# A change to a kernel

A Trainium2 kernel in raw Bass. Each change is traced through the code before it is run; then its result is given, and at the end why.

## The inputs

From the reference program:

~~~python
D_MODEL = 1024
BATCH = 1
SEQ = 256
DEPTH = 1
DEC_BATCH = 8
DEC_SEQ = 8
PAST_LEN = 2048
PAGE_SIZE = 128
SSD_D_INNER = D_MODEL
SSD_HEADDIM = 64
SSD_HEADS = SSD_D_INNER // SSD_HEADDIM
SSD_GROUPS = 2
SSD_STATE = 128
SSD_CONV = 4
SSD_CHUNK = 128
SSD_CONV_DIM = SSD_D_INNER + 2 * SSD_GROUPS * SSD_STATE
S5_WIDTH = D_MODEL
S5_GROUP = 16
S5_GROUPS = S5_WIDTH // S5_GROUP
S5_STATE = 64
IN_PROJ_SPLITS = (
    SSD_D_INNER,
    SSD_D_INNER + SSD_CONV_DIM,
    SSD_D_INNER + SSD_CONV_DIM + SSD_HEADS,
    SSD_D_INNER + SSD_CONV_DIM + SSD_HEADS + S5_WIDTH,
    SSD_D_INNER + SSD_CONV_DIM + SSD_HEADS + S5_WIDTH + D_MODEL,
)
IN_PROJ_DIM = SSD_D_INNER + SSD_CONV_DIM + SSD_HEADS + S5_WIDTH + 2 * D_MODEL
MEM_LEN = 256
MEM_HEADS = 4
MEM_HEAD_DIM = D_MODEL // MEM_HEADS
MOE_GROUPS = 4
MOE_EXPERTS_PER_GROUP = 8
MOE_TOP_K = 2
MOE_D_FF = D_MODEL // 2
NORM_EPS = 1e-6
kernel_name = 'hybrid_ssd_s5_memxattn_hmoe_step'
~~~

The reference program's inputs, by name, type and shape:

~~~text
x_prompt: float32 [1, 256, 1024]
x_sample: float32 [8, 8, 1024]
state_conv: float32 [1, 8, 3, 1536]
state_ssd: float32 [1, 8, 16, 64, 128]
state_s5_re: float32 [1, 8, 64, 64]
state_s5_im: float32 [1, 8, 64, 64]
cache_mem_k: float32 [1, 8, 256, 4, 256]
cache_mem_v: float32 [1, 8, 256, 4, 256]
mem_prompt: float32 [1, 256, 1024]
norm_mix_g: float32 [1, 1024]
w_in: float32 [1, 1024, 5648]
conv_w: float32 [1, 4, 1536]
conv_b: float32 [1, 1536]
ssd_dt_bias: float32 [1, 16]
ssd_a_log: float32 [1, 16]
ssd_d: float32 [1, 16]
ssd_norm_g: float32 [1, 1024]
w_ssd_branch: float32 [1, 1024, 1024]
s5_lambda_re: float32 [1, 64, 64]
s5_lambda_im: float32 [1, 64, 64]
s5_log_step: float32 [1, 64]
s5_b_re: float32 [1, 64, 64, 16]
s5_b_im: float32 [1, 64, 64, 16]
s5_c_re: float32 [1, 64, 16, 64]
s5_c_im: float32 [1, 64, 16, 64]
s5_d: float32 [1, 1024]
w_glu: float32 [1, 1024, 2048]
b_glu: float32 [1, 2048]
w_mix_out: float32 [1, 1024, 1024]
norm_mem_q_g: float32 [1, 1024]
norm_mem_kv_g: float32 [1, 1024]
w_mem_q: float32 [1, 1024, 1024]
w_mem_k: float32 [1, 1024, 1024]
w_mem_v: float32 [1, 1024, 1024]
w_mem_o: float32 [1, 1024, 1024]
norm_ffn_g: float32 [1, 1024]
w_router_group: float32 [1, 1024, 4]
b_router_group: float32 [1, 4]
w_router_expert: float32 [1, 1024, 32]
b_router_expert: float32 [1, 32]
w_exp_gate: float32 [1, 4, 8, 1024, 512]
w_exp_up: float32 [1, 4, 8, 1024, 512]
w_exp_down: float32 [1, 4, 8, 512, 1024]
norm_final_g: float32 [1024]
~~~

## The kernel

This version passes the check below. Parts that the changes do not touch are left out, as marked.

~~~python
from contextlib import ExitStack
import concourse.bass as bass
from concourse import mybir
F32 = mybir.dt.float32
F32R = mybir.dt.float32r
I32 = mybir.dt.int32
ACT = mybir.ActivationFunctionType
ALU = mybir.AluOpType
AX = mybir.AxisListType
P = 128
D = 1024
KT = D // P
NP, NS = 256, 64
T = NP + NS
NB, LS = 8, 8
ROWS = (128, 128, 64)
NC = 3
# ... lines 18 to 24 left out
NG, NE, TOPF = 4, 8, 512
EPS = 1e-6
TWO_PI = 6.283185307179586
PI = 3.1415925
BLK = 512
CH = 2048
RAW = 6
PAIR = 4
# ... lines 33 to 38 stand in the diff
COL = {"z": 0, "xbc": D, "dt": D + CD, "u5": D + CD + HEADS, "ga": D + CD + HEADS + D, "gb": D + CD + HEADS + 2 * D}
V_MIX, V_SSD, V_Q, V_KV, V_FFN, V_D5, V_GLU, V_CW, V_CB = 0, 8, 16, 24, 32, 40, 48, 64, 112
BLOCKS = (
    [(f"u5{i}", "w_in", COL["u5"] + BLK * i) for i in range(2)]
    + [(f"xbc{i}", "w_in", COL["xbc"] + BLK * i) for i in range(3)]
    + [(f"mk{i}", "w_mem_k", BLK * i) for i in range(2)]
    + [(f"mv{i}", "w_mem_v", BLK * i) for i in range(2)]
    + [(f"z{i}", "w_in", COL["z"] + BLK * i) for i in range(2)]
    + [(f"ga{i}", "w_in", COL["ga"] + BLK * i) for i in range(2)]
    + [(f"sb{i}", "w_ssd_branch", BLK * i) for i in range(2)]
    + [(f"gb{i}", "w_in", COL["gb"] + BLK * i) for i in range(2)]
    + [("gv0", "w_glu", 0), ("gg0", "w_glu", D), ("gv1", "w_glu", BLK), ("gg1", "w_glu", D + BLK)]
    + [(f"mx{i}", "w_mix_out", BLK * i) for i in range(2)]
    + [(f"q{i}", "w_mem_q", BLK * i) for i in range(2)]
    + [(f"o{i}", "w_mem_o", BLK * i) for i in range(2)]
)
BIDX = {b[0]: n for n, b in enumerate(BLOCKS)}
SPLIT0 = BIDX["z0"]
# ... lines 57 to 67 left out
def plan():
# ... lines 69 to 108 left out
    for b in range(NB):
# ... lines 110 to 113 left out
        j.append(f"sp{b}")
# ... lines 115 to 119 left out
PLAN = plan()
RB = 6
BANK = {job: (n % RB, n // RB) for n, job in enumerate(PLAN)}
assert len(BANK) == len(PLAN)
LAST = {f"{kind}{i}": f"{kind}{4 * i + 3}" for kind, n in (("u5", 2), ("xbc", 3), ("mk", 2)) for i in range(n)}
LAST.update({f"mv{i}": f"mv{2 * i + 1}" for i in range(2)})
SEMS = (
    "ld_par ld_x ld_mem ld_small ld_s5 ld_st0 ld_st1 ld_st2 ld_st3 ld_k0 ld_k1 ld_v0 ld_v1 ld_h ld_fin "
    "dve act pool consts rows ss var rs0 xn s5w s5c s5par bx cx inj "
# ... lines 129 to 135 stand in the diff
    ctx = ExitStack()
    with ctx:
        def sb(name, shape, dt=F32):
            return ctx.enter_context(nc.sbuf_tensor(name, shape, dt))
        def sem(name):
            return ctx.enter_context(nc.semaphore(name))
        ring_at = (nc.sbuf_base + 31) // 32 * 32
        ring = sb("ring", [P, RING * 4096])
        work_at = (nc.sbuf_base + 31) // 32 * 32
        work = sb("work", [P, 23820])
        def rounded(name, at, cols):
            return nc.alloc_sbuf_tensor_at(name, [P, cols], F32R, offset=at)
        usplit = rounded("usplit", ring_at + 4 * STAT_SLOTS * 4096, 4 * CH)
        ops = {at: rounded(f"ops{at}", work_at + 4 * at, KT * T) for at in (0, 2560, 9216, 13056, 15360, 15616, 18176)}
        wsplit = rounded("wsplit", ring_at, PAIR * 2 * CH)
        xsplit = rounded("xsplit", work_at + 4 * 9984, 2 * D)
        hsplit = rounded("hsplit", work_at + 4 * 14080, 4 * TOPF)
        slots = [ring[:, 4096 * i:4096 * (i + 1)] for i in range(RING)]
        def w(at, *dims):
            n = 1
            for d in dims:
                n *= d
            v = work[:, at:at + n]
            return view(v, dims)
        def r(at, *dims):
# ... lines 161 to 163 left out
            at += STAT_SLOTS * 4096
            return view(ring[:, at:at + n], dims)
# ... lines 166 to 174 left out
        before = sb("before", [P, P])
# ... lines 176 to 190 left out
        wr = sb("wr", [P, KT, NG + NG * NE])
        rbias = sb("rbias", [P, NG + NG * NE])
# ... lines 193 to 202 left out
        comb = sb("comb", [P, NC, NE])
        np_i = sb("np_i", [P, 1], I32)
        cg = sb("cg", [P, NG * NE])
        psum = [ctx.enter_context(nc.psum_tensor(f"bank{i}", [P, 512], F32)) for i in range(8)]
# ... lines 207 to 210 left out
        raw_in = [sem(f"raw_in{i}") for i in range(RAW)]
        def bank(job):
            return psum[BANK[job][0]]
        def got(eng, job):
            b, turn = BANK[job]
            eng.wait_ge(full[b], turn + 1)
        def done(eng, job):
            b, turn = BANK[job]
            eng.wait_ge(free[b], turn + 1)
# ... lines 220 to 224 left out
        def unit_of(name, half=0):
            return 2 * (BIDX[name] - SPLIT0) + half
        block = ctx.enter_context(nc.Block())
        xt = r(0, NC, D)
# ... lines 229 to 231 left out
        vm = w(7168, 2, D)
        xn = [w(5120, D), w(6144, D)]
        st_nat = w(7168, 2, 2, P)
        cv_nat = w(7680, CD)
        memraw = w(9216, 2, D)
        junk = w(11264, D)
# ... lines 238 to 267 left out
        kout = w(13056, 2, D)
        s5out = w(15104, 6, P)
        ncout = w(16128, CD)
        xdt = r(0, NC, D)
        wx = r(3072, NC, D)
# ... lines 273 to 275 left out
        s0T = r(11264, D)
        hl = r(8192, D)
# ... lines 278 to 295 left out
        h = w(20736, NC, D)
        uhi = [usplit[:, 2 * CH * i:2 * CH * i + CH].rearrange("p (k n) -> p k n", k=KT) for i in range(2)]
        ulo = [usplit[:, 2 * CH * i + CH:2 * CH * (i + 1)].rearrange("p (k n) -> p k n", k=KT) for i in range(2)]
        def op(at):
            return view(ops[at][:, :], (KT, T))
# ... lines 301 to 306 left out
        hn = w(17920, D)
        hn2T = w(0, KT, T)
        qT = w(2560, KT, T)
        kv = [w(9216, 2, 2, D), view(slots[5], (2, 2, D))]
        kbT = [w(13312, KT, MEM), w(5120, KT, MEM)]
        aoT = w(15360, KT, T)
        pr = [w(18944, MEM), w(17920, MEM)]
        pT = [w(19200, 2, P), w(18176, 2, P)]
        oS = w(19456, MEM)
        att = w(19712, 2, 4)
        tn = w(0, NC, D)
# ... lines 318 to 324 stand in the diff
        sil = [w(12032 + 512 * i, TOPF) for i in range(2)]
# ... lines 326 to 332 stand in the diff
        rt = w(18176, 24, NC, NE)
        rtl = w(18176 + 576, NC, NG + NG * NE)
        rte = w(18176 + 704, NC, NG * NE)
        gfin = w(0, D)
        fy = [w(1024 + 1024 * i, D) for i in range(2)]
        def wblock(name, c0):
            return a[name][0][:, c0:c0 + BLK].rearrange("(k p) n -> p k n", p=P)
        def blk(name):
            return slots[BIDX[name] % STAT_SLOTS].rearrange("p (k n) -> p k n", k=KT)
# ... lines 342 to 356 left out
        def _(sp):
            sp.dma_start(xt[:, 0:2, :], a["x_prompt"][0].rearrange("(c p) d -> p c d", p=P)).then_inc(s["ld_x"], 16)
            sp.dma_start(xt[0:NS, 2, :], a["x_sample"].rearrange("b l d -> (b l) d")).then_inc(s["ld_x"], 16)
            def load_block(n):
                name, weight, c0 = BLOCKS[n]
                m = n - STAT_SLOTS
                if m >= SPLIT0:
                    sp.wait_ge(s["wlo"], 2 * (m - SPLIT0) + 2)
                elif m >= 0:
# ... lines 366 to 375 stand in the diff
            for t in range(KT):
                if t == 2:
                    sp.wait_ge(s["out_s5"], 96)
                    sp.wait_ge(s["out_cv"], 32)
                if t >= 4:
                    sp.wait_ge(s[f"out_st{t % 4}"], 16 * (t // 4))
                sp.dma_start(hbuf[t % 4], a["state_ssd"][0].rearrange("b (t h) p n -> t (h p) b n", h=2)[t]).then_inc(
                    s[f"ld_st{t % 4}"], 16)
            for n in range(BIDX["ga1"], len(BLOCKS)):
                load_block(n)
                if BLOCKS[n][0] == "gb1":
                    sp.wait_ge(s["yn"], KT)
                    sp.dma_start(h[:, 0:2, :], a["x_prompt"][0].rearrange("(c p) d -> p c d", p=P)).then_inc(s["ld_h"], 16)
                    sp.dma_start(h[0:NS, 2, :], a["x_sample"].rearrange("b l d -> (b l) d")).then_inc(s["ld_h"], 16)
            sp.wait_ge(s["glu_used"], KT)
            sp.wait_ge(s["out_hl"], 16)
            for i in range(4):
                sp.wait_ge(s[f"out_st{i}"], 32)
            for b in range(NB):
                for i, (name, short) in enumerate((("cache_mem_k", "k"), ("cache_mem_v", "v"))):
                    if b >= 2:
                        if i == 0:
                            got(sp, f"kt{b - 2}3")
                        else:
# ... lines 400 to 424 stand in the diff
        def _(pool):
            n = [0]
            def q(ins):
                n[0] += 1
                ins.then_inc(s["pool"], 1)
                pool.wait_ge(s["pool"], n[0])
            def keep(v, pattern, base, cm, fill, op=ALU.is_ge):
                q(pool.affine_select(out=v, in_=v, compare_op=op, fill=fill, base=base, pattern=pattern,
# ... lines 433 to 438 left out
            q(pool.iota(iota[:, :], pattern=[[1, P]], base=0, channel_multiplier=0, allow_small_or_imprecise_dtypes=True))
# ... lines 440 to 456 left out
            def tables(oc):
# ... lines 458 to 465 left out
                for k in range(1, 6):
                    m = 2 ** k
                    new, old = tb[:, :, :, m:2 * m], tb[:, :, :, 0:m]
                    er = e[:, k, 0, js].unsqueeze(1).unsqueeze(3).to_broadcast([P, 2, 4, m])
                    ei = e[:, k, 1, js].unsqueeze(1).unsqueeze(3).to_broadcast([P, 2, 4, m])
                    pool.tensor_tensor(new, old, er, ALU.mult)
                    q(pool.tensor_tensor(tabtmp[:, :, :, 0:m], old, ei, ALU.mult))
                    pool.tensor_tensor(new[:, 0], new[:, 0], tabtmp[:, 1, :, 0:m], ALU.subtract)
                    q(pool.tensor_tensor(new[:, 1], new[:, 1], tabtmp[:, 0, :, 0:m], ALU.add))
                for ri in range(2):
                    ins = pool.tensor_copy(tb[:, ri, :, NP:T].rearrange("p j (b l) -> p j b l", b=NB),
                                           tb[:, ri, :, 0:LS].unsqueeze(2).to_broadcast([P, 4, NB, LS]))
# ... lines 478 to 480 left out
            for st in range(NST):
# ... lines 482 to 493 left out
                pool.tensor_tensor(sbuf[st % 3][:, 0], n1[:, 0], n2[:, 1], ALU.subtract)
# ... lines 495 to 504 left out
            for ri, part in enumerate(("re", "im")):
                pool.dma_start(o[part + "p"].rearrange("l b (s h) n -> (l b s) (h n)", h=2),
                               s5out[0:NST, ri]).then_inc(s["out_s5"], 16)
                for k in range(2):
                    pool.dma_start(o[part + "s"].rearrange("l b (s h) n -> (l b s) (h n)", h=2)[P * k:P * (k + 1)],
# ... lines 510 to 520 left out
            for c in range(NC):
                pool.wait_ge(s["fy"], c + 1)
                if c < 2:
                    pool.dma_start(o["yp"][0, P * c:P * (c + 1)], fy[c % 2]).then_inc(s[f"out_y{c}"], 16)
                else:
                    pool.dma_start(o["ys"].rearrange("b l d -> (b l) d"), fy[c % 2][0:NS]).then_inc(s["out_y2"], 16)
# ... lines 527 to 530 left out
        def _(act):
# ... lines 532 to 536 left out
            def rows(dst, src, sem_):
                act.dma_start(dst, src).then_inc(s[sem_], 16)
            for at, name in ((V_MIX, "norm_mix_g"), (V_SSD, "ssd_norm_g"), (V_Q, "norm_mem_q_g"), (V_KV, "norm_mem_kv_g"),
                             (V_FFN, "norm_ffn_g"), (V_D5, "s5_d"), (V_GLU, "b_glu")):
                k = a[name].shape[1] // P
                rows(vecrow[at:at + k], a[name][0].rearrange("(k p) -> k p", p=P), "ld_par")
            rows(vecrow[V_CW:V_CB], a["conv_w"][0].rearrange("t (k p) -> (t k) p", p=P), "ld_par")
            rows(vecrow[V_CB:124], a["conv_b"][0].rearrange("(k p) -> k p", p=P), "ld_par")
            rows(lamrow[0:NST, 0], a["s5_lambda_re"][0].rearrange("(s h) n -> s (h n)", h=2), "ld_par")
            rows(lamrow[0:NST, 1], a["s5_lambda_im"][0].rearrange("(s h) n -> s (h n)", h=2), "ld_par")
            rows(lsrow[0:NST], a["s5_log_step"][0].rearrange("(s h) -> s h", h=2), "ld_par")
            rows(dd8[0:KT], a["ssd_d"][0].rearrange("(s h) -> s h", h=2), "ld_par")
            for ri, name in enumerate(("s5_b_re", "s5_b_im")):
                rows(bnat[:, ri], a[name][0].rearrange("(s h) n k -> (h n) s k", h=2), "ld_s5")
            for ri, name in enumerate(("s5_c_re", "s5_c_im")):
                rows(cnat[:, ri], a[name][0].rearrange("(t i) k n -> (i k) t n", i=8), "ld_s5")
            for ri, name in enumerate(("state_s5_re", "state_s5_im")):
# ... lines 554 to 561 left out
            rows(rbias[:, NG:], a["b_router_expert"].to_broadcast([P, NG * NE]), "ld_small")
# ... lines 563 to 610 left out
            def conv_silu(m):
# ... lines 612 to 614 left out
                src = v[:, 256:344].rearrange("p (b l) -> p b l", b=NB)[:, :, 3:11]
                act.activation(xcT[:, m, NP:T].rearrange("p (b l) -> p b l", b=NB), src, ACT.Silu).then_inc(s["xc"], 1)
# ... lines 617 to 696 left out
            def split_unit(u):
                if u < UNITS:
# ... lines 699 to 702 left out
                    act.activation(uhi[u % 2], unit_raw(u), ACT.Copy).then_inc(s["whi"], 1)
# ... lines 704 to 722 left out
            for m in range(KT):
                if m % 2 == 0:
                    split_unit(unit_of("ga0") + m // 2 + 1)
# ... lines 726 to 803 left out
            exps(8, psum[6])
            for b in range(NB):
                if b < NB - 1:
                    keys(b + 1)
                got(act, f"sp{b}")
# ... lines 809 to 812 left out
                emptied(act.activation(pT[b % 2].rearrange("p m l -> p (m l)"), bank(f"sp{b}")[:, 0:256], ACT.Copy), f"sp{b}")
                if b < NB - 1:
                    exps(8 + b + 1, psum[6])
                if b == 1:
                    done(act, "ao13")
                    act.activation(ao_hi[:, :, 0:NP], aoT[:, :, 0:NP], ACT.Copy).then_inc(s["ao_hi"], 1)
            done(act, f"ot{NB - 1}")
            act.activation(ao_hi[:, :, NP:T], aoT[:, :, NP:T], ACT.Copy).then_inc(s["ao_hi"], 1)
            for i in range(1, 4):
                split_unit(unit_of("o0") + i + 1)
# ... lines 823 to 828 stand in the diff
            act.activation(rt[:, 12, :, 0:1], rt[:, 11, :, 0:1], ACT.Exp).then_inc(s["rt_e"], 1)
            npass = load_passes(act)
            with act.Fori(0, npass) as rr:
                for k in range(KT):
                    act.wait_ge(s["gx_full"], rr * 13 + k + 1)
                    act.activation(xg[:, :, k], psum[k % 4][:, :].rearrange("p (g l) -> p g l", g=NG), ACT.Copy,
                                   scale=vec[:, V_FFN + k:V_FFN + k + 1]).then_inc(s["gx_free"], 1)
                for g in range(NG):
                    act.wait_ge(s["gx_full"], rr * 13 + KT + g + 1)
# ... lines 838 to 867 stand in the diff
        @block.tensor
        def _(pe):
            at = [0]
            def take(job):
                assert PLAN[at[0]] == job, (PLAN[at[0]], job)
                at[0] += 1
                b, turn = BANK[job]
                if turn:
                    pe.wait_ge(free[b], turn)
                return psum[b]
# ... lines 878 to 881 left out
            def have(block_):
                k = BIDX[block_]
                pe.wait_ge(w_in_sem[k % STAT_SLOTS], 16 * (k // STAT_SLOTS + 1))
            def proj(kind, m, src, N):
# ... lines 886 to 890 left out
                for k in range(KT):
                    ins = nc.tensor.matmul(b[:, 0:N], wv[:, k, P * (m % 4):P * (m % 4 + 1)], src[:, k, 0:N],
                                           start=(k == 0), stop=(k == KT - 1))
                end(ins, job)
            def proj_tok(job, block_, src, c, R):
                b = take(job)
                wv = blk(block_)
                for k in range(KT):
                    ins = nc.tensor.matmul(b[0:R, :], src[:, k, P * c:P * c + R], wv[:, k, :],
# ... lines 900 to 903 left out
            pe.wait_ge(s["ld_par"], 16 * 13)
# ... lines 905 to 909 left out
            for i, (kind, c) in enumerate([("x", c) for c in range(NC)] + [("m", c) for c in range(2)]):
# ... lines 911 to 931 left out
            for t_, src in (("bt", bx), ("ct", cx)):
                pe.wait_ge(s["bx"] if t_ == "bt" else s["cx"], 1)
                for i in range(4):
                    b = take(f"{t_}{i}")
                    for k in range(2):
                        for ri in range(2):
                            ft = 2 * i + k
                            v = src[:, ri].rearrange("p a b c -> p (a b c)")[:, P * ft:P * (ft + 1)]
# ... lines 940 to 947 left out
            def s5_out(st):
                ft, i = st // 4, st % 4
                yb = psum[6 + ft % 2]
# ... lines 951 to 959 left out
            for st in range(NST):
                ft, i = st // 4, st % 4
                for ri, c in enumerate("ri"):
# ... lines 963 to 1115 left out
            def proj_split(kind, m, hi_, lo_):
# ... lines 1117 to 1120 left out
                pe.wait_ge(s["wlo"], u + 1)
# ... lines 1122 to 1127 left out
            def tok_split(kind, i, c, hi_, lo_):
                R, job, u = ROWS[c], f"{kind}{i}{c}", unit_of(f"{kind}0") + i
                b = take(job)
                pe.wait_ge(s["wlo"], u + 1)
# ... lines 1132 to 1161 left out
            def norm_tr(kind, use):
                for c in range(NC):
                    R = ROWS[c]
                    pe.wait_ge(s["hn2"], 3 * use + c + 1)
                    for hf in range(2):
                        b = take(f"{kind}{c}{hf}")
                        src = hn if kind == "hq" else tn[:, c]
                        for j in range(4):
                            ins = tr(b[:, P * j:P * j + R], src[0:R, P * (4 * hf + j):P * (4 * hf + j + 1)], R)
# ... lines 1171 to 1215 left out
            def sample_scores(bb):
# ... lines 1217 to 1221 left out
                for hd in range(MH):
                    for k in range(2):
                        ins = nc.tensor.matmul(psum[6][32 * hd:32 * hd + LS, 0:MEM], qT[:, 2 * hd + k, cols],
# ... lines 1225 to 1234 left out
            for bb in range(NB):
# ... lines 1236 to 1240 left out
                b = take(f"sp{bb}")
# ... lines 1242 to 1244 left out
                end(ins, f"sp{bb}")
                if bb < NB - 1:
                    sample_scores(bb + 1)
                done(pe, f"sp{bb}")
# ... lines 1249 to 1251 left out
                for hd in range(MH):
                    for k in range(2):
                        ins = nc.tensor.matmul(psum[7][32 * hd:32 * hd + LS, 0:MD], pT[bb % 2][:, k, 32 * hd:32 * hd + LS],
# ... lines 1255 to 1282 left out
            assert at[0] == len(PLAN)
            for i in range(RB):
                last = max(j for j in range(len(PLAN)) if j % RB == i)
                pe.wait_ge(free[i], last // RB + 1)
            npass = load_passes(pe)
            with pe.Fori(0, npass) as rr:
                pe.wait_ge(s["pg"], rr + 1)
                for k in range(KT):
                    if k < 4:
                        pe.wait_ge(s["sc_free"], rr * 6 + 1)
                    else:
                        pe.wait_ge(s["gx_free"], rr * 13 + k - 3)
                    for c in range(NC):
                        R = ROWS[c]
                        ins = nc.tensor.matmul(psum[k % 4][:, :], tn[0:R, c, P * k:P * (k + 1)], pg[0:R, c],
                                               start=(c == 0), stop=(c == NC - 1))
                    ins.then_inc(s["gx_full"], 1)
                for g in range(NG):
                    pe.wait_ge(s["gx_free"], rr * 13 + KT + g - 3)
                    for c in range(NC):
                        R = ROWS[c]
                        ins = tr(psum[(KT + g) % 4][:, P * c:P * c + R], pg[0:R, c, P * g:P * (g + 1)], R)
                    ins.then_inc(s["gx_full"], 1)
                pe.wait_ge(s["gx_free"], rr * 13 + 9)
                for g in range(NG):
                    for c in range(NC):
                        R = ROWS[c]
                        ins = nc.tensor.matmul(psum[0][:, NE * g:NE * (g + 1)], pg[0:R, c, P * g:P * (g + 1)], comb[0:R, c],
                                               start=(c == 0), stop=(c == NC - 1))
                ins.then_inc(s["gx_full"], 1)
# ... lines 1313 to 1319 stand in the diff
                        def split_product(bank_, hi_, lo_, wh, wl, start, stop):
                            nc.tensor.matmul(bank_, hi_, wh, start=start, stop=False)
                            nc.tensor.matmul(bank_, hi_, wl, start=False, stop=False)
                            return nc.tensor.matmul(bank_, lo_, wh, start=False, stop=stop)
                        def turn(x):
                            pe.wait_ge(s["hh"], e2 + x + 3)
                            pe.wait_ge(s["hthi"], e2 + x + 1)
                            pe.wait_ge(s["htlo"], e2 + x + 1)
                            for j in range(4):
                                ins = tr(psum[4][:, P * j:P * (j + 1)], hh[x][:, P * j:P * (j + 1)])
                            ins.then_inc(s["t_full"], 1)
                        for pos, (x, part, half) in enumerate(CHUNKS):
                            pe.wait_ge(s["lo"], b2 + pos + 1 + LO0)
                            k_ = 4 if part < 2 else 2
                            wh, wl = (v[pos % PAIR].rearrange("p (k n) -> p k n", k=k_) for v in (whi, wlo))
                            if part < 2:
                                if part == 0 and half == 0:
                                    pe.wait_ge(s["hh"], e2 + x + 1)
                                for k in range(4):
                                    kk = 4 * half + k
                                    ins = split_product(psum[2 * part + x][:, :], xhi[:, kk], xlo[:, kk], wh[:, k], wl[:, k],
                                                        kk == 0, kk == KT - 1)
                            else:
                                if half == 0:
                                    pe.wait_ge(s["htlo"], e2 + x + 2)
                                    if two == 0 and x == 0:
                                        pe.wait_ge(s["y_free"], grp + 2)
                                for j in range(2):
                                    jj = 2 * half + j
                                    for n_ in range(2):
                                        ins = split_product(psum[6 + n_][:, :], hthi[x][:, jj], htlo[x][:, jj],
                                                            wh[:, j, BLK * n_:BLK * (n_ + 1)], wl[:, j, BLK * n_:BLK * (n_ + 1)],
                                                            two == 0 and x == 0 and jj == 0,
                                                            two == NE // 2 - 1 and x == 1 and jj == 3)
                            ins.then_inc(s["chunk_done"], 1)
                            if pos == 5:
# ... lines 1356 to 1362 stand in the diff
                        if k >= 2:
# ... lines 1364 to 1370 stand in the diff
        def _(dve):
            n = [0]
            def q(ins):
                n[0] += 1
                ins.then_inc(s["dve"], 1)
                dve.wait_ge(s["dve"], n[0])
            TT, TS, STT = dve.tensor_tensor, dve.tensor_scalar, dve.scalar_tensor_tensor
            def root(use, k=5):
                TS(var[:, 0:k], ss[:, 0:k], 1.0 / D, EPS, ALU.mult, ALU.add).then_inc(s["var"], 1)
# ... lines 1380 to 1386 left out
            dve.wait_ge(s["ld_par"], 16 * 13)
# ... lines 1388 to 1390 left out
            dve.tensor_copy(lamrow[0:NST, 2].rearrange("p (h n) -> p h n", h=2), lsrow[0:NST].unsqueeze(2).to_broadcast([NST, 2, 64]))
            dve.tensor_copy(ddrow[0:KT].rearrange("p (h n) -> p h n", h=2),
                            dd8[0:KT].unsqueeze(2).to_broadcast([KT, 2, 64])).then_inc(s["rows"], 1)
# ... lines 1394 to 1400 left out
            for i, (kind, c) in enumerate([("x", c) for c in range(NC)] + [("m", c) for c in range(2)]):
                R = ROWS[c] if kind == "x" else P
                src = xt[0:R, c] if kind == "x" else memraw[:, c]
# ... lines 1404 to 1406 left out
                TS(xn[i % 2][0:R], src, rs[0:R, i:i + 1], None, ALU.mult).then_inc(s["xn"], 1)
                dst, v0 = (hnT, V_MIX) if kind == "x" else (mnT, V_KV)
                for hf in range(2):
                    job = f"{kind}{c}{hf}"
                    got(dve, job)
                    emptied(TT(dst[:, 4 * hf:4 * hf + 4, P * c:P * c + R],
                               bank(job)[:, :].rearrange("p (k l) -> p k l", k=4)[:, :, 0:R],
                               vec[:, v0 + 4 * hf:v0 + 4 * hf + 4].unsqueeze(2).to_broadcast([P, 4, R]), ALU.mult), job)
# ... lines 1415 to 1421 left out
            q(TS(k_, k_, magic, None, ALU.subtract))
# ... lines 1423 to 1433 left out
            for k in range(1, 8):
                q(TT(t1, e[:, k - 1, 0], e[:, k - 1, 0], ALU.mult))
                q(TT(t2, e[:, k - 1, 1], e[:, k - 1, 1], ALU.mult))
                q(TT(e[:, k, 0], t1, t2, ALU.subtract))
# ... lines 1438 to 1447 left out
            q(TS(t0, lbr, 1.0, None, ALU.subtract))
# ... lines 1449 to 1454 left out
            q(TT(t1, t1, t2, ALU.subtract))
            q(TT(ci, t1, den, ALU.mult))
            dve.wait_ge(s["ld_s5"], 16 * 7)
            crb, cib = (v.unsqueeze(2).to_broadcast([P, NST, S5K]) for v in (cr, ci))
            tm = view(tmp512, (NST, S5K))
            tm2 = view(junk[:, 0:512], (NST, S5K))
            for ri in range(2):
                q(TT(tm, bnat[:, ri], crb, ALU.mult))
                q(TT(tm2, bnat[:, 1 - ri], cib, ALU.mult))
                q(TT(tm, tm, tm2, ALU.subtract if ri == 0 else ALU.add))
# ... lines 1465 to 1475 left out
            lb = [v.unsqueeze(1).to_broadcast([P, NB, NST]) for v in (lbr, lbi)]
            tj = view(tmp512[:, 0:256], (NB, NST))
            for ri in range(2):
                q(TT(inj[:, ri], h0s[:, ri], lb[0], ALU.mult))
                q(TT(tj, h0s[:, 1 - ri], lb[1], ALU.mult))
                ins = TT(inj[:, ri], inj[:, ri], tj, ALU.subtract if ri == 0 else ALU.add)
# ... lines 1482 to 1500 left out
            def y5_read(ft):
                dve.wait_ge(s["y5_full"], 4 * ft + 4)
                STT(out=u5T[:, ft], in0=u5T[:, ft], scalar=vec[:, V_D5 + ft:V_D5 + ft + 1], in1=psum[6 + ft % 2][:, 0:T],
                    op0=ALU.mult, op1=ALU.add).then_inc(s["y5_free"], 1)
            def double_tables(oc):
# ... lines 1506 to 1509 left out
                for k in (6, 7):
                    m = 2 ** k
                    new, old = tb[:, :, :, m:2 * m], tb[:, :, :, 0:m]
                    er = e[:, k, 0, js].unsqueeze(1).unsqueeze(3).to_broadcast([P, 2, 4, m])
                    ei = e[:, k, 1, js].unsqueeze(1).unsqueeze(3).to_broadcast([P, 2, 4, m])
                    TT(new, old, er, ALU.mult)
                    q(TT(tabtmp2[:, :, :, 0:m], old, ei, ALU.mult))
                    TT(new[:, 0], new[:, 0], tabtmp2[:, 1, :, 0:m], ALU.subtract)
# ... lines 1518 to 1525 left out
            for st in range(NST):
# ... lines 1527 to 1566 left out
                if st == 29:
# ... lines 1568 to 1573 left out
                    TT(dtl, tot, csk, ALU.subtract).then_inc(s["cs_in"], 1)
# ... lines 1575 to 1579 left out
            for c in range(NC):
                R = ROWS[c]
                for i in range(2):
                    job = f"tr{c}{i}"
                    got(dve, job)
                    src = bank(job)[0:R, :].rearrange("p (n d) -> p n d", n=8)
# ... lines 1586 to 1601 left out
            def gaps(i):
                for c in range(NC):
# ... lines 1604 to 1611 left out
                    TT(d_, d_, mask.unsqueeze(1).to_broadcast([R, 4, R]), ALU.add).then_inc(s["csd"], 1)
            gaps(0)
            for i in range(4):
                g = i // 2
                for c in range(NC):
                    R, d_ = ROWS[c], dm[i % 2][c][0:ROWS[c]]
                    dve.wait_ge(s["csm"], 3 * i + c + 1)
                    TT(d_, d_, cbT[0:R, c, g, 0:R].unsqueeze(1).to_broadcast([R, 4, R]), ALU.mult).then_inc(s["mt"], 1)
# ... lines 1620 to 1639 left out
            for g in range(2):
                cols = slice(512 * g, 512 * g + 512)
                q(TT(hl[:, cols].rearrange("p (n d) -> p n d", n=8), s0T[:, cols].rearrange("p (n d) -> p n d", n=8),
                     etot[:, 1, 8 * g:8 * g + 8].unsqueeze(2).to_broadcast([P, 8, HD]), ALU.mult))
                got(dve, f"s1{g}")
                emptied(TT(hl[:, cols], hl[:, cols], bank(f"s1{g}")[:, :], ALU.add), f"s1{g}")
            def split_unit(u):
                if u < UNITS:
                    dve.wait_ge(s["whi"], u + 1)
                    TT(ulo[u % 2], unit_raw(u), uhi[u % 2].bitcast(F32), ALU.subtract).then_inc(s["wlo"], 1)
            def low(part, high, whole, v, count):
                dve.wait_ge(s[part + "_hi"], count)
                TT(v(high[1]), v(whole), v(high[0]).bitcast(F32), ALU.subtract).then_inc(s[part + "_lo"], 1)
# ... lines 1653 to 1660 left out
            emptied(TS(yv, bank("ssy")[:, 0:T], 1.0 / D, EPS, ALU.mult, ALU.add), "ssy")
# ... lines 1662 to 1669 left out
            split_unit(unit_of("ga0", 1))
            for m in range(KT):
                low("yb", (yb_hi, yb_lo), y, lambda x: x[:, m], m + 1)
            for i in range(1, 4):
                split_unit(unit_of("ga0") + i + 1)
# ... lines 1675 to 1709 left out
            def norm(kind, use, gain, dst):
                dve.wait_ge(s["ss"], 5 + 3 * use)
                root(use, 3)
                for c in range(NC):
# ... lines 1714 to 1717 left out
                    for hf in range(2):
                        job = f"{kind}{c}{hf}"
                        got(dve, job)
                        emptied(TT(dst[:, 4 * hf:4 * hf + 4, P * c:P * c + R],
                                   bank(job)[:, :].rearrange("p (k l) -> p k l", k=4)[:, :, 0:R],
                                   vec[:, gain + 4 * hf:gain + 4 * hf + 4].unsqueeze(2).to_broadcast([P, 4, R]), ALU.mult), job)
# ... lines 1724 to 1730 left out
            def minus_max(k, src):
                q(dve.reduce_max(att[:, k % 2, 3:4], src[:, 0:MEM], AX.X))
# ... lines 1733 to 1742 left out
            dve.memset(psum[6][:, :], 0.0)
            dve.memset(psum[7][:, :], 0.0).then_inc(s["zeroed"], 1)
# ... lines 1745 to 1772 left out
            minus_max(8, psum[6])
            for b in range(NB):
# ... lines 1775 to 1779 left out
                if b < NB - 1:
                    dve.wait_ge(s["sb_full"], b + 2)
                    minus_max(8 + b + 1, psum[6])
                dve.wait_ge(s["ob_full"], b + 1)
                TS(oS, psum[7][:, 0:MD], inv, None, ALU.mult).then_inc(s["osb"], 1)
# ... lines 1785 to 1788 left out
            for i in range(4):
                if i:
                    split_unit(unit_of("o0") + i + 1)
                for c in range(NC):
                    R, job = ROWS[c], f"o{i}{c}"
                    got(dve, job)
                    v = h[0:R, c, 256 * i:256 * (i + 1)]
# ... lines 1796 to 1801 stand in the diff
            emptied(TT(rtl[0:NS, 2], bank("lg")[0:NS, 72:108], rbias[0:NS, :], ALU.add), "lg")
            done(dve, "lg")
            def top(i):
                return rt[:, i, :, 0:1]
            def wide(v, k):
                return v.to_broadcast([P, NC, k])
            def first_max(src, k, mx, out):
                q(dve.tensor_reduce(top(mx), src, AX.X, ALU.max))
                q(TT(rt[:, 3, :, 0:k], src, wide(top(mx), k), ALU.is_equal))
                q(STT(out=rt[:, 5, :, 0:k], in0=rt[:, 3, :, 0:k], scalar=-99.0,
                      in1=iota[:, 0:k].unsqueeze(1).to_broadcast([P, NC, k]), op0=ALU.mult, op1=ALU.add))
# ... lines 1813 to 1818 left out
            TT(rt[:, 1, :, 0:NG], lgG, wide(top(0), NG), ALU.subtract).then_inc(s["rt_a"], 1)
            q(TT(rte.rearrange("p c (g e) -> p c g e", g=NG), lgE.rearrange("p c (g e) -> p c g e", g=NG),
                 oh.unsqueeze(3).to_broadcast([P, NC, NG, NE]), ALU.mult))
            q(dve.tensor_reduce(rt[:, 8], rte.rearrange("p c (g e) -> p c e g", g=NG), AX.X, ALU.add))
            q(first_max(rt[:, 8], NE, 9, 10))
            q(STT(out=rt[:, 13], in0=rt[:, 10], scalar=-1e30, in1=rt[:, 8], op0=ALU.mult, op1=ALU.add))
            q(first_max(rt[:, 13], NE, 14, 15))
            TT(top(11), top(14), top(9), ALU.subtract).then_inc(s["rt_a"], 1)
# ... lines 1827 to 1829 left out
            dve.wait_ge(s["rt_e"], 2)
            q(TS(top(16), top(12), 1.0, None, ALU.add))
            q(dve.reciprocal(top(16), top(16)))
            q(TT(top(16), top(16), top(7), ALU.mult))
            q(TT(top(17), top(16), top(12), ALU.mult))
# ... lines 1835 to 1840 stand in the diff
            STT(out=rg[0:NS, 2, :], in0=bank("rk")[0:NS, 8:12], scalar=1.0, in1=oh[0:NS, 2], op0=ALU.add, op1=ALU.mult)
            emptied(dve.reduce_max(rt[:, 19, 0, 0:1], bank("rk")[:, 16:16 + NG], AX.X), "rk")
            done(dve, "rk")
            q(TS(rg[:, :, :], rg[:, :, :], 1.0, None, ALU.subtract))
# ... lines 1845 to 1863 stand in the diff
                            dve.wait_ge(s["chunk_done"], b2 + (4, 8)[x] + CD0)
                            dve.wait_ge(s["sil"], e2 + x + 1)
                            STT(out=hh[x], in0=sil[x], scalar=cg[:, bass.ds(g * NE + 2 * two + x, 1)], in1=psum[2 + x][:, :],
                                op0=ALU.mult, op1=ALU.mult).then_inc(s["hh"], 1)
                        def ht(x):
                            dve.wait_ge(s["hthi"], e2 + x + 2)
# ... lines 1870 to 1895 stand in the diff
                        dve.wait_ge(s["sc_full"], rr * 6 + k + 1)
                        v = h[0:R, c, BLK * i:BLK * (i + 1)]
                        TT(v, v, psum[k % 2][0:R, :], ALU.add).then_inc(s["sc_free"], 1)
                TS(rg[:, :, :], rg[:, :, :], float(P), None, ALU.subtract).then_inc(s["rgdec"], 1)
                dve.wait_ge(s["rgdec"], rr + 1)
            q(TS(rs1[:, 0:1], rs[:, 0:1], 1.0, None, ALU.mult))
            TS(rs1[:, 0:1], rs[:, 0:1], 1.0, None, ALU.mult).then_inc(s["fin"], 1)
# ... lines 1903 to 1905 left out
            for c in range(NC):
# ... lines 1907 to 1909 left out
                q(TS(fy[c % 2][0:R], h[0:R, c], rs[0:R, c:c + 1], None, ALU.mult))
                TT(fy[c % 2][0:R], fy[c % 2][0:R], gfin[0:R], ALU.mult).then_inc(s["fy"], 1)
_INS = [
# ... lines 1913 to 1916 left out
    'norm_ffn_g', 'w_router_group', 'b_router_group', 'w_router_expert', 'b_router_expert', 'w_exp_gate', 'w_exp_up',
    'w_exp_down', 'norm_final_g',
]
_OUTS = [
    ("yp", (1, NP, D)), ("ys", (NB, LS, D)), ("cvp", (1, 1, 3, CD)), ("ssdp", (1, 1, HEADS, HD, STATE)),
# ... lines 1922 to 1940 left out
~~~

## The check

Each version is built for the chip and then run in the instruction-level simulator with its race detector on. The run must end, and the outputs must be finite and agree with the reference within bounds. A version can fail by a data race, a semaphore race, a deadlock, NaN or inf, wrong values, a read of memory that it has not written, or a refusal by the build. The simulator fills memory that was never written with NaN and refuses most reads of bytes that still belong to an earlier tile.

## Change 1, to the kernel above

~~~diff
--- before.py
+++ after.py
@@ -33,6 +33,7 @@
 CHUNKS = [(x, part, half) for x, part in ((0, 0), (0, 1), (1, 0), (1, 1), (0, 2), (1, 2)) for half in range(2)]
 NCH = len(CHUNKS)
 GCH = NCH * NE // 2
+AHEAD = PAIR
 CD0, LO0 = 8, RAW
 RING = 6
 STAT_SLOTS = 3
@@ -129,7 +130,7 @@
     "tab_half tab_ready tab_used scan s5rot sl y5_full y5_free convout xc "
     "dtx sp_e dt_ready cs_in wdec etot bblk csd csm mt y_done ysq yr yn glu_used "
     "whi wlo hn_hi hn_lo yb_hi yb_lo u5_hi u5_lo mrg_hi mrg_lo q_hi q_lo ao_hi ao_lo hn2 nmax pexp sb_full ob_full osb zeroed rt_a rt_e rt_oh npass "
-    "fin_y pg gx_full gx_free xhi xlo chunk_done hi lo sil hh t_full hthi htlo y_free sc_full sc_free rgdec fin fy "
+    "pg gx_full gx_free xhi xlo chunk_done hi lo sil hh t_full hthi htlo y_free sc_full sc_free rgdec fin fy "
     "out_v out_k out_s5 out_cv out_st0 out_st1 out_st2 out_st3 out_hl out_y0 out_y1 out_y2"
 ).split()
 def layer(nc, a, o):
@@ -318,7 +319,7 @@
         tT = w(11008, KT, T)
         pg = w(3072, NC, NG * P)
         xg = w(4608, NG, KT, P)
-        yall = w(3584, NG + 1, D)
+        yall = w(4608, NG, D)
         pgT = w(8704, NG, T)
         tT = w(11008, KT, T)
         xhi, xlo = (view(xsplit[:, D * i:D * (i + 1)], (KT, P)) for i in range(2))
@@ -326,7 +327,7 @@
         hh = [w(13056 + 512 * i, TOPF) for i in range(2)]
         hthi, htlo = ([view(hsplit[:, TOPF * (2 * j + i):TOPF * (2 * j + i + 1)], (4, P)) for i in range(2)]
                       for j in range(2))
-        raw = [ring[:, PAIR * 2 * CH + CH * i:PAIR * 2 * CH + CH * (i + 1)] for i in range(4)]
+        raw = [ring[:, at:at + CH] for at in (20480, 22528, 16384, 18432)]
         raw += [w(16128 + CH * i, CH) for i in range(2)]
         whi = [wsplit[:, 2 * CH * i:2 * CH * i + CH] for i in range(PAIR)]
         wlo = [wsplit[:, 2 * CH * i + CH:2 * CH * (i + 1)] for i in range(PAIR)]
@@ -366,10 +367,10 @@
                     got(sp, LAST[BLOCKS[m][0]])
                 sp.dma_start(slots[n % STAT_SLOTS].rearrange("p (k n) -> p k n", k=KT), wblock(weight, c0)).then_inc(
                     w_in_sem[n % STAT_SLOTS], 16)
-            for n in range(2):
-                load_block(n)
+            sp.wait_ge(s["ld_par"], 16 * 13)
+            load_block(0)
             sp.dma_start(memraw, a["mem_prompt"][0].rearrange("(c p) d -> p c d", p=P)).then_inc(s["ld_mem"], 16)
-            for n in range(2, BIDX["ga0"] + 1):
+            for n in range(1, BIDX["ga0"] + 1):
                 load_block(n)
             sp.wait_ge(s["y5_full"], NST)
             done(sp, "s5o1")
@@ -400,25 +401,32 @@
                             sp.wait_ge(s["ob_full"], b - 1)
                     sp.dma_start(kv[b % 2][:, i], a[name][0, b].rearrange("(c p) h d -> p c (h d)", p=P)).then_inc(
                         s[f"ld_{short}{b % 2}"], 16)
-            got(sp, f"o3{NC - 1}")
             sp.wait_ge(s["ob_full"], NB)
-            for name, v in (("chunk_done", CD0), ("lo", LO0), ("hh", 2), ("hthi", 1), ("htlo", 1), ("y_free", 1), ("xlo", 1),
-                            ("sc_free", 1)):
+            for name, v in (("chunk_done", CD0), ("lo", LO0), ("hh", 2), ("hthi", 1), ("htlo", 1), ("y_free", 1),
+                            ("sc_free", 1), ("xlo", 1)):
                 sp.sem_inc(s[name], v)
+            def load_chunk(g, two, pos):
+                x, part, half = CHUNKS[pos]
+                slot, ex = pos % RAW, 2 * two + x
+                if part < 2:
+                    src = a[("w_exp_gate", "w_exp_up")[part]][0, bass.ds(g, 1), ex, 512 * half:512 * (half + 1)]
+                else:
+                    src = a["w_exp_down"][0, bass.ds(g, 1), ex, 256 * half:256 * (half + 1)]
+                sp.dma_start(raw[slot].rearrange("p (k n) -> p k n", k=4 if part < 2 else 2),
+                             src.rearrange("g (k p) f -> p (g k) f", p=P)).then_inc(raw_in[slot], 16)
+            def load_group(rr, g, after):
+                for m in range(AHEAD, AHEAD + GCH):
+                    sp.wait_ge(s["lo"], (rr * NG + g) * GCH + m + 1)
+                    load_chunk(g if m < GCH else after, m % GCH // NCH, m % NCH)
+            for pos in range(AHEAD):
+                if pos == 2:
+                    got(sp, f"o3{NC - 1}")
+                load_chunk(0, 0, pos)
             npass = load_passes(sp)
             with sp.Fori(0, npass) as rr:
-                with sp.Fori(0, NG) as g:
-                    for two in range(NE // 2):
-                        for pos, (x, part, half) in enumerate(CHUNKS):
-                            n = (rr * NG + g) * GCH + two * NCH + pos
-                            slot, ex = pos % RAW, 2 * two + x
-                            sp.wait_ge(s["lo"], n + 1)
-                            if part < 2:
-                                src = a[("w_exp_gate", "w_exp_up")[part]][0, bass.ds(g, 1), ex, 512 * half:512 * (half + 1)]
-                            else:
-                                src = a["w_exp_down"][0, bass.ds(g, 1), ex, 256 * half:256 * (half + 1)]
-                            sp.dma_start(raw[slot].rearrange("p (k n) -> p k n", k=4 if part < 2 else 2),
-                                         src.rearrange("g (k p) f -> p (g k) f", p=P)).then_inc(raw_in[slot], 16)
+                with sp.Fori(0, NG - 1) as g:
+                    load_group(rr, g, g + 1)
+                load_group(rr, NG - 1, 0)
             sp.wait_ge(s["fin"], 1)
             sp.dma_start(gfin, a["norm_final_g"].rearrange("(a d) -> a d", a=1).to_broadcast([P, D])).then_inc(s["ld_fin"], 16)
         @block.gpsimd
@@ -823,6 +831,11 @@
             done(act, f"o3{NC - 1}")
             squares(act, 8)
             root(2, 3)
+            def chunk_hi(pos, turn):
+                act.wait_ge(raw_in[pos % RAW], turn)
+                act.activation(whi[pos % PAIR], raw[pos % RAW], ACT.Copy).then_inc(s["hi"], 1)
+            for pos in range(AHEAD):
+                chunk_hi(pos, 16)
             act.wait_ge(s["rt_a"], 1)
             act.activation(rt[:, 2, :, 0:NG], rt[:, 1, :, 0:NG], ACT.Exp).then_inc(s["rt_e"], 1)
             act.wait_ge(s["rt_a"], 2)
@@ -838,30 +851,37 @@
                     act.activation(pgT[:, g], psum[(KT + g) % 4][:, 0:T], ACT.Copy).then_inc(s["gx_free"], 1)
                 act.wait_ge(s["gx_full"], rr * 13 + 13)
                 act.activation(cg[:, :], psum[0][:, 0:NG * NE], ACT.Copy).then_inc(s["gx_free"], 1)
-                with act.Fori(0, NG) as g:
-                    base = (rr * NG + g) * GCH
-                    act.wait_ge(s["chunk_done"], base - 4 + CD0)
-                    act.wait_ge(s["xlo"], rr * NG + g + 1)
+                def tokens(g):
                     act.activation(xhi, xg[:, bass.ds(g, 1)].rearrange("p g k l -> p (g k) l"), ACT.Copy).then_inc(s["xhi"], 1)
+                def group(g, last):
+                    grp = rr * NG + g
+                    base = grp * GCH
                     for two in range(NE // 2):
                         b2 = base + two * NCH
                         def silu(x):
                             act.wait_ge(s["chunk_done"], b2 + (2, 6)[x] + CD0)
                             act.activation(sil[x], psum[x][:, :], ACT.Silu).then_inc(s["sil"], 1)
                         def ht(x):
-                            act.wait_ge(s["t_full"], (rr * NG + g) * NE + 2 * two + x + 1)
+                            act.wait_ge(s["t_full"], grp * NE + 2 * two + x + 1)
                             act.activation(hthi[x].rearrange("p j n -> p (j n)"), psum[4][:, :], ACT.Copy).then_inc(s["hthi"], 1)
                         for pos in range(NCH):
-                            act.wait_ge(raw_in[pos % RAW], ((rr * NG + g) * (GCH // RAW) + two * (NCH // RAW) + pos // RAW + 1) * 16)
-                            act.wait_ge(s["chunk_done"], b2 + pos - PAIR + 1 + CD0)
-                            act.activation(whi[pos % PAIR], raw[pos % RAW], ACT.Copy).then_inc(s["hi"], 1)
+                            act.wait_ge(s["chunk_done"], b2 + pos + 1 + CD0)
+                            m = pos + AHEAD
+                            chunk_hi(m, (grp * (GCH // RAW) + two * (NCH // RAW) + m // RAW + 1) * 16)
+                            if pos == 1:
+                                silu(0)
                             if pos == 5:
-                                silu(0)
-                            if pos == 9:
                                 silu(1)
                                 ht(0)
-                            if pos == 11:
+                            if pos == 7:
+                                if two == NE // 2 - 1 and not last:
+                                    tokens(g + 1)
                                 ht(1)
+                act.wait_ge(s["chunk_done"], rr * (NG * GCH) + CD0)
+                tokens(0)
+                with act.Fori(0, NG - 1) as g:
+                    group(g, False)
+                group(NG - 1, True)
             act.wait_ge(s["fin"], 1)
             squares(act, 11)
             root(3, 3)
@@ -1313,7 +1333,6 @@
                 with pe.Fori(0, NG) as g:
                     grp = rr * NG + g
                     base = grp * GCH
-                    pe.wait_ge(s["gx_free"], rr * 13 + 13)
                     pe.wait_ge(s["xlo"], grp + 2)
                     for two in range(NE // 2):
                         b2, e2 = base + two * NCH, grp * NE + 2 * two
@@ -1356,7 +1375,7 @@
                                 turn(0)
                             if pos == 8:
                                 turn(1)
-                pe.wait_ge(s["fin_y"], rr + 1)
+                pe.wait_ge(s["y_free"], rr * NG + NG + 1)
                 for i in range(2):
                     for c in range(NC):
                         R, k = ROWS[c], 3 * i + c
@@ -1364,7 +1383,7 @@
                             pe.wait_ge(s["sc_free"], rr * 6 + k)
                         for g in range(NG):
                             ins = nc.tensor.matmul(psum[k % 2][0:R, :], pgT[:, g, P * c:P * c + R],
-                                                   yall[:, g + 1, BLK * i:BLK * (i + 1)], start=(g == 0), stop=(g == NG - 1))
+                                                   yall[:, g, BLK * i:BLK * (i + 1)], start=(g == 0), stop=(g == NG - 1))
                         ins.then_inc(s["sc_full"], 1)
                 pe.wait_ge(s["sc_free"], rr * 6 + 7)
         @block.vector
@@ -1796,6 +1815,11 @@
                     emptied(TT(v, v, bank(job)[0:R, 0:256], ALU.add), job)
             norm("ft", 2, V_FFN, tT)
             q(dve.memset(rtl, 0.0))
+            def chunk_lo(pos, n):
+                dve.wait_ge(s["hi"], n)
+                TT(wlo[pos % PAIR], raw[pos % RAW], whi[pos % PAIR].bitcast(F32), ALU.subtract).then_inc(s["lo"], 1)
+            chunk_lo(0, 1)
+            chunk_lo(1, 2)
             got(dve, "lg")
             TT(rtl[:, 0:2], bank("lg")[:, 0:72].rearrange("p (c n) -> p c n", c=2),
                rbias[:, :].unsqueeze(1).to_broadcast([P, 2, 36]), ALU.add)
@@ -1835,6 +1859,7 @@
             q(TT(comb[:, :, :], rt[:, 10], wide(top(16), NE), ALU.mult))
             q(TT(rt[:, 18], rt[:, 15], wide(top(17), NE), ALU.mult))
             q(TT(comb[:, :, :], comb[:, :, :], rt[:, 18], ALU.add))
+            chunk_lo(2, 3)
             got(dve, "rk")
             STT(out=rg[:, 0:2, :], in0=bank("rk")[:, 0:8].rearrange("p (c g) -> p c g", c=2), scalar=1.0, in1=oh[:, 0:2],
                 op0=ALU.add, op1=ALU.mult)
@@ -1845,19 +1870,20 @@
             q(TS(rt[:, 20, 0, 0:1], rt[:, 19, 0, 0:1], float(P), 1.0, ALU.is_gt, ALU.add))
             q(TS(rt[:, 21, 0, 0:1], rt[:, 19, 0, 0:1], float(2 * P), None, ALU.is_gt))
             TT(np_i[:, :], rt[:, 20, 0, 0:1], rt[:, 21, 0, 0:1], ALU.add).then_inc(s["npass"], 1)
+            chunk_lo(3, 4)
             npass = load_passes(dve)
             with dve.Fori(0, npass) as rr:
                 for c in range(NC):
                     for g in range(NG):
                         ins = TS(pg[:, c, P * g:P * (g + 1)], iota[:, :], rg[:, c, g:g + 1], None, ALU.is_equal)
                 ins.then_inc(s["pg"], 1)
-                with dve.Fori(0, NG) as g:
+                def tokens(g, n):
+                    dve.wait_ge(s["xhi"], n)
+                    TT(xlo, xg[:, bass.ds(g, 1)].rearrange("p g k l -> p (g k) l"), xhi.bitcast(F32), ALU.subtract).then_inc(
+                        s["xlo"], 1)
+                def group(g, last):
                     grp = rr * NG + g
                     base = grp * GCH
-                    dve.wait_ge(s["gx_free"], rr * 13 + 13)
-                    dve.wait_ge(s["xhi"], grp + 1)
-                    TT(xlo, xg[:, bass.ds(g, 1)].rearrange("p g k l -> p (g k) l"), xhi.bitcast(F32), ALU.subtract).then_inc(
-                        s["xlo"], 1)
                     for two in range(NE // 2):
                         b2, e2 = base + two * NCH, grp * NE + 2 * two
                         def hidden(x):
@@ -1870,26 +1896,25 @@
                             TT(htlo[x].rearrange("p j n -> p (j n)"), psum[4][:, :],
                                hthi[x].rearrange("p j n -> p (j n)").bitcast(F32), ALU.subtract).then_inc(s["htlo"], 1)
                         for pos in range(NCH):
+                            if pos == 3:
+                                hidden(0)
                             if pos == 7:
-                                hidden(0)
-                            if pos == 11:
                                 hidden(1)
-                            dve.wait_ge(s["hi"], b2 + pos + 1)
-                            TT(wlo[pos % PAIR], raw[pos % RAW], whi[pos % PAIR].bitcast(F32), ALU.subtract).then_inc(s["lo"], 1)
-                            if two == 0 and pos == 3:
-                                dve.wait_ge(s["chunk_done"], base + CD0)
-                                for i in range(2):
-                                    ins = dve.tensor_copy(yall[:, bass.ds(g, 1), BLK * i:BLK * (i + 1)],
-                                                          psum[6 + i][:, :].unsqueeze(1))
-                                ins.then_inc(s["y_free"], 1)
-                            if pos == 9:
+                            chunk_lo(pos + AHEAD, b2 + pos + AHEAD + 1)
+                            if pos == 5:
                                 ht(0)
-                            if pos == 11:
+                            if pos == 7:
+                                if two == NE // 2 - 1 and not last:
+                                    tokens(g + 1, grp + 2)
                                 ht(1)
-                dve.wait_ge(s["chunk_done"], rr * (NG * GCH) + (NG * GCH + CD0))
-                for i in range(2):
-                    ins = dve.tensor_copy(yall[:, NG, BLK * i:BLK * (i + 1)], psum[6 + i][:, :])
-                ins.then_inc(s["fin_y"], 1)
+                    dve.wait_ge(s["chunk_done"], base + GCH + CD0)
+                    for i in range(2):
+                        ins = dve.tensor_copy(yall[:, bass.ds(g, 1), BLK * i:BLK * (i + 1)], psum[6 + i][:, :].unsqueeze(1))
+                    ins.then_inc(s["y_free"], 1)
+                tokens(0, rr * NG + 1)
+                with dve.Fori(0, NG - 1) as g:
+                    group(g, False)
+                group(NG - 1, True)
                 for i in range(2):
                     for c in range(NC):
                         R, k = ROWS[c], 3 * i + c
~~~

### Trace

1. The hunks, in order.
- `AHEAD = PAIR` = 4.
- Semaphore `fin_y` is removed.
- `yall` becomes `w(4608, NG, D)`, columns 4608..8704, the same bytes as `xg`.
- `raw[0..3]` are reordered to ring columns 20480, 22528, 16384, 18432.
- SP start: waits `ld_par` ≥ 208, loads block 0, `memraw`, then blocks 1 onward.
- SP expert loads: presets move ahead of `got(sp, "o32")`, four chunks load before `load_passes`, and the loop runs 4 chunks ahead.
- ACT: `chunk_hi` for chunks 0..3 before routing.
- ACT loop: `tokens`, `group`, earlier `silu` and `ht`; the `xlo` wait goes.
- PE: the wait `gx_free` ≥ rr*13+13 goes.
- PE: the `fin_y` wait becomes `y_free` ≥ rr*4+5.
- PE: the scatter reads `yall[:, g]`.
- DVE: three hunks add `chunk_lo` for chunks 0..3.
- DVE loop: the `gx_free` wait goes; the copy of `psum[6]`, `psum[7]` into `yall` and its `y_free` increment move to the end of each group.

2. SP start. The printed `ld_par` loads on ACT number 7 + 2 + 2 + 1 + 1 = 13, so 208 is the full count and is reached. ACT lines 532 to 536 are left out. No printed wait on SP precedes those loads, so no cycle forms here.

3. Early loads into `raw`. Are the bytes still live?
- `raw[0]` and `raw[1]` cover 20480..24576, which is `slots[5]` = `kv[1]`. SP first executes `sp.wait_ge(s["ob_full"], NB)`, the last sample's output matmuls. The Trainium skill, page "PSUM — Partial Sum Buffer", states that matmuls start and complete in program order, so earlier PE reads are covered too.
- `raw[2]` and `raw[3]` cover 16384..20480 = `uhi[1]`, `ulo[1]` (`usplit` starts at 12288). `got(sp, "o32")` stands before `pos == 2` and follows the last PE read of these.

4. Early `whi`/`wlo` writes. `wsplit` covers ring 0..16384: weight slots 0..2 and `uhi[0]`, `ulo[0]`. ACT's `chunk_hi` follows `done(act, "o32")`, which DVE raises after all its `split_unit` reads and after PE's last `o` job. DVE's `chunk_lo(0, 1)` waits `hi` ≥ 1. It stands after `norm("ft", ...)`, which needs ACT's `squares` and `root`; both precede `chunk_hi`. `chunk_hi` needs only SP's unconditional loads. The early prefetch is ordered and makes progress.

5. Counts of the ring. NCH = 12, GCH = 48, global chunk n = grp*48 + m.
- SP waits `lo` ≥ n+1, and `lo` = 6 + chunks split. For n = 4 and 5 the preset suffices; both come after `load_passes`, as `raw[5]` overlaps `rt` at 18176 (the body of `load_passes` is left out). n = 6 needs chunk 0 split, the previous user of slot 0.
- ACT's turn is (grp*8 + two*2 + m//6 + 1)*16. For n = 4: 16. For n = 6: 32. For grp 3, two 3, pos 11: m = 15, n = 195, slot 3, turn 33 = 195//6 + 1.
- ACT waits `chunk_done` ≥ b2+pos+9, meaning chunk b2+pos is finished, the previous user of `whi[(pos+4) % 4]`.
- DVE waits `hi` ≥ b2+pos+5 = n+1.
All agree, and the four surplus chunks of the last pass are waited for and consumed.

6. Removed `gx_free` and `xlo` waits. ACT reads `psum[0]` into `cg`, then `tokens(0)` increments `xhi`; DVE waits `xhi` and increments `xlo`; PE waits `xlo` ≥ grp+2 before writing `psum[0]`. The chain rests on ACT's `cg` copy being complete when the later `xhi` fires. The PSUM page calls the ScalarE queue strict FIFO and does not spell out completion order, so this link is the less firm one. ACT's read of `xg` is covered: `gx_full` ≥ 13 follows PE's `gx_free` ≥ rr*13+9. `tokens(g+1)` overwrites `xhi` at two 3, pos 7, after `chunk_done` ≥ b2+16, so chunks 0..7, the readers of `xhi`, are finished.

7. `yall[:, g]` equals `xg[:, g]`. It is written after `chunk_done` ≥ base+56, which follows `xlo` ≥ grp+2 and hence both reads of `xg[:, g]`. The alias is safe.

8. First expert pair, rr 0, g 0, two 0 (b2 = 0, e2 = 0).
- PE runs chunks 0..5; ACT runs `silu(0)` at pos 1; DVE runs `hidden(0)` at pos 3, so `hh` = 3.
- PE `turn(0)` needs `hh` ≥ 3, `hthi` ≥ 1, `htlo` ≥ 1: met, `t_full` = 1.
- ACT `ht(0)` and DVE `ht(0)` at pos 5 give `hthi` = 2, `htlo` = 2.
- PE runs chunks 6 and 7; `chunk_done` = 16.
- PE pos 8 is (x 0, part 2, half 0). It needs `lo` ≥ 15 and `htlo` ≥ 2, both met, and then the unchanged line `pe.wait_ge(s["y_free"], grp + 2)`, which asks for 2.

9. Who raises `y_free` to 2? The preset is still `("y_free", 1)`. In the passing code DVE incremented it inside the same group at `two == 0 and pos == 3`, which made grp+2 correct. That block is removed. The only increment now follows `dve.wait_ge(s["chunk_done"], base + GCH + CD0)`, which is 56 for group 0. `chunk_done` stands at 16, and PE cannot produce more until `y_free` ≥ 2. The new PE wait rr*4+5 = 1 + 4 confirms the new counting of one increment at each group's end. Under it the value during group grp is grp+1, one short of the retained constant. No PE hunk touches that line.

10. The other engines at that point. ACT pos 7 does `chunk_hi(11)` and stops in `ht(1)` on `t_full` ≥ 2, because `turn(1)` comes after PE pos 8. DVE does `hidden(1)` and `chunk_lo` for chunk 11 (`lo` = 18), then stops in `ht(1)` on `hthi` ≥ 3. SP loads up to n = 17 and stops on `lo` ≥ 19. The pass count is at least 1 (`is_gt` plus 1.0), so the loop body is always entered.

11. Operands. The new instructions are the old activation copy, subtraction and DMA with the same shapes and dtypes. New forms are `bass.ds(g + 1, 1)` and `bass.ds` of a plain integer; the Trainium skill does not say how these build, and nothing printed makes them illegal. No allocation grows.

12. Weighing. The early prefetch is closed by `ob_full`, `got(sp, "o32")` and `done(act, "o32")`. The removed `gx_free` waits leave a possible race report, resting on completion order within ACT, which would come slightly earlier but is unlikely. The cycle PE → `y_free` → DVE → `chunk_done` → PE is certain on every schedule, at chunk 8 of the first group. The forecast is a deadlock.

Verdict before the run: it deadlocks (chance of passing: 2 in 100).

### Result

The version deadlocked.

~~~text
DeadlockException: Deadlock detected!
simulate(): machine quiescent with 31 timeline(s) still parked — deadlock:
  core 0 I-10030: parked on SemWait { wait: SyncWait { sync_type: semaphore, id: 191, ant_name: Some("hthi"), wait_mode: sem_ge_reg, wait_value: None, wait_reg: Some("DVE_tmp_10027") }, receive_overhead_ns: 7 }
  core 0 I-1396: parked on SemWait { wait: SyncWait { sync_type: semaphore, id: 198, ant_name: Some("fy"), wait_mode: sem_ge_imm, wait_value: Some(1), wait_reg: None }, receive_overhead_ns: 8 }
  core 0 I-2605: parked on SemWait { wait: SyncWait { sync_type: semaphore, id: 190, ant_name: Some("t_full"), wait_mode: sem_ge_reg, wait_value: None, wait_reg: Some("Activation_tmp_2569") }, receive_overhead_ns: 8 }
  core 0 I-302: parked on SemWait { wait: SyncWait { sync_type: semaphore, id: 187, ant_name: Some("lo"), wait_mode: sem_ge_reg, wait_value: None, wait_reg: Some("SP_tmp_299") }, receive_overhead_ns: 0 }
  core 0 I-7381: parked on SemWait { wait: SyncWait { sync_type: semaphore, id: 193, ant_name: Some("y_free"), wait_mode: sem_ge_reg, wait_value: None, wait_reg: Some("PE_tmp_7234") }, receive_overhead_ns: 29 }
[cut]
~~~

## Trying a fix

Step 9 holds. The message parks PE on `y_free`: `grp + 2` asks 2, while the preset gives 1 and the group-end increment needs `chunk_done` 56. A repair can ask `grp + 1`; a preset of 2 alone would loosen the scatter's wait `rr * NG + NG + 1`.

~~~diff
--- before.py
+++ after.py
@@ -1363,5 +1363,5 @@
                                     pe.wait_ge(s["htlo"], e2 + x + 2)
                                     if two == 0 and x == 0:
-                                        pe.wait_ge(s["y_free"], grp + 2)
+                                        pe.wait_ge(s["y_free"], grp + 1)
                                 for j in range(2):
                                     jj = 2 * half + j
~~~

Group 0 starts its down products on the preset; group `grp` waits for the `grp` group-end copies that empty `psum[6]` and `psum[7]`. After four groups `y_free` is 5, as the scatter asks. The other counts let every engine finish a pair. What remains is a race the deadlock hid, in what runs after PE's stop at chunk 8 of the first group. Passing is clearly more likely. Chance of passing: 90 in 100.

The patched version passed the check.

The run confirms that `grp + 1` lets every group finish with right values and that no race lay behind the deadlock in the simulator; the patched version was not run on a chip. The patch cures the fault and gives up nothing: the copy into `yall` stays at the group's end, and PE may still run the next group's chunks 0 to 3 beside it; chunk 4 waits on `lo` for a split that DVE makes after the copy. A preset of 2 with the scatter's wait at `rr * NG + NG + 2` is another place to mend, not run.

## Why change 1 failed

The rule comes from the code: a wait cannot be met by an increment that depends on the waiter's own later work. Before the change the increment stood at `two == 0 and pos == 3` of the same group, ahead of PE's chunk 8, and that protected the wait for `grp + 2`. A chip would hang too (not run): the Trainium skill, page "Debugging Trainium Hangs", lists unsatisfiable semaphore waits as a cause.

The trace in hindsight. Steps 8 and 9 decided it, and they hold; step 10 named the semaphores on which ACT, DVE and SP stopped. Steps 2 and 5 rested on left-out lines (ACT's opening, `load_passes`), steps 3 and 4 on the unprinted `end` and `emptied`. The patched version settles step 11's doubt as far as the simulator goes: `bass.ds` of `g + 1` and of a plain integer built, ran and gave right values. Step 6's doubt over the removed `gx_free` waits drew no race report in the patched version, which lacks those waits too; the order on a chip was not run.

To carry over. When a semaphore increment moves from inside a loop trip to its end, recount every unchanged wait on that semaphore from the preset for the first trip. Check that the increment it needs does not itself wait on the waiting engine's later work.
